# Finer-grained weight loads around the hand-over from the early ring to the paired ring: more halved early chunks, and separate chunk loads in the first step of each five-expert turn

A Trainium2 kernel in raw Bass, reviewed for correctness before it was run.

## The reference

~~~python
import jax, jax.numpy as jnp
from jax import lax
import numpy as np
D_MODEL = 1024
BATCH = 1
SEQ = 256
DEPTH = 1
CHUNK = 64
Q_BLOCK = 128
EPS = 1e-6
D_ATTN = D_MODEL // 2
HEAD_DIM = 64
N_HEADS = D_ATTN // HEAD_DIM
N_IDX_HEADS = 4
IDX_DIM = 64
TOPK_MAX = 256
D_POOL = D_MODEL // 2
POOL_WINDOWS = (2, 4, 8, 16)
N_POOL_GROUPS = len(POOL_WINDOWS)
POOL_GROUP_DIM = D_POOL // N_POOL_GROUPS
N_BRANCH = 2
N_EXPERTS = 32
TOP_K_EXPERTS = 4
D_EXPERT = D_MODEL
SWIGLU_LIMIT = 7.0
SWIGLU_ALPHA = 1.702
_WIDTHS = (D_ATTN, D_ATTN, D_ATTN, N_IDX_HEADS * IDX_DIM, IDX_DIM, N_IDX_HEADS, D_POOL, N_BRANCH * D_MODEL)
D_IN_PROJ = sum(_WIDTHS)
SPLIT_OFFSETS = tuple(int(v) for v in np.cumsum(_WIDTHS)[:-1])
kernel_name = "hybrid_dsa_pool_moe_block"
def _rmsnorm(x, g):
    xf = x.astype(jnp.float32)
    xf = xf * lax.rsqrt(jnp.mean(xf * xf, axis=-1, keepdims=True) + EPS)
    return (xf * g.astype(jnp.float32)).astype(x.dtype)
def _gather_rows(kb, ib):
    return kb[ib]
def _dsa_attention(q, k, v, iq, ik, iw, q_norm_g, k_norm_g):
    B_, S_ = q.shape[0], q.shape[1]
    L = S_
    topk = min(TOPK_MAX, L // 4)
    n_blocks = S_ // Q_BLOCK
    q = _rmsnorm(q, q_norm_g)
    k = _rmsnorm(k, k_norm_g)
    scale = HEAD_DIM ** -0.5
    idx_scale = IDX_DIM ** -0.5
    iw = iw.astype(jnp.float32) * (N_IDX_HEADS ** -0.5)
    key_pos = jnp.arange(S_)
    def to_blocks(a):
        return jnp.swapaxes(a.reshape((B_, n_blocks, Q_BLOCK) + a.shape[2:]), 0, 1)
    def one_block(args):
        qb, iqb, iwb, blk = args
        t = blk * Q_BLOCK + jnp.arange(Q_BLOCK)
        limit = (t // CHUNK + 1) * CHUNK
        admissible = key_pos[None, :] < limit[:, None]
        dots = jnp.einsum('bthd,bsd->bths', iqb, ik).astype(jnp.float32) * idx_scale
        score = jnp.einsum('bths,bth->bts', jax.nn.relu(dots), iwb)
        score = jnp.where(admissible[None], score, -jnp.inf)
        _, sel = lax.top_k(score, topk)
        valid = sel < limit[None, :, None]
        ksel = jax.vmap(_gather_rows)(k, sel)
        vsel = jax.vmap(_gather_rows)(v, sel)
        logits = jnp.einsum('bthd,btkhd->bhtk', qb, ksel).astype(jnp.float32) * scale
        logits = jnp.where(valid[:, None], logits, -jnp.inf)
        p = jax.nn.softmax(logits, axis=-1)
        return jnp.einsum('bhtk,btkhd->bthd', p.astype(vsel.dtype), vsel)
    out = lax.map(one_block, (to_blocks(q), to_blocks(iq), to_blocks(iw), jnp.arange(n_blocks)))
    out = jnp.swapaxes(out, 0, 1).reshape(B_, S_, N_HEADS * HEAD_DIM)
    return out
def _pool_mixer(u, pool_w, pool_b, pool_scale):
    B_, S_, _ = u.shape
    uf = u.astype(jnp.float32)
    csum = jnp.concatenate([jnp.zeros((B_, 1, D_POOL), jnp.float32), jnp.cumsum(uf, axis=1)], axis=1)
    t = jnp.arange(S_)
    groups = []
    for g, w in enumerate(POOL_WINDOWS):
        sl = slice(g * POOL_GROUP_DIM, (g + 1) * POOL_GROUP_DIM)
        lo = jnp.maximum(t + 1 - w, 0)
        cnt = (t + 1 - lo).astype(jnp.float32)
        c = csum[:, :, sl]
        mean = (c[:, 1:] - jnp.take(c, lo, axis=1)) / cnt[None, :, None]
        groups.append(mean - uf[:, :, sl])
    y = jnp.stack(groups, axis=2).astype(u.dtype)
    y = jnp.einsum('bsgc,gcd->bsgd', y, pool_w).reshape(B_, S_, D_POOL)
    return (y + pool_b) * pool_scale
def _moe(h, router_w, router_b, w1, b1, w2, b2):
    B_, S_, D_ = h.shape
    tok = h.reshape(-1, D_)
    logits = (tok @ router_w).astype(jnp.float32) + router_b.astype(jnp.float32)
    topv, topi = lax.top_k(logits, TOP_K_EXPERTS)
    topw = jax.nn.softmax(topv, axis=-1)
    combine = jnp.sum(jax.nn.one_hot(topi, N_EXPERTS, dtype=jnp.float32) * topw[..., None], axis=1)
    out = jnp.zeros(tok.shape, jnp.float32)
    for e in range(N_EXPERTS):
        gu = tok @ w1[e] + b1[e]
        gate = jnp.minimum(gu[:, :D_EXPERT], SWIGLU_LIMIT)
        lin = jnp.clip(gu[:, D_EXPERT:], -SWIGLU_LIMIT, SWIGLU_LIMIT)
        act = (lin + 1) * gate * jax.nn.sigmoid(SWIGLU_ALPHA * gate)
        out = out + combine[:, e:e + 1] * (act @ w2[e] + b2[e])
    return out.reshape(B_, S_, D_).astype(h.dtype)
def setup_inputs(seed: int = 0) -> dict:
    key = jax.random.key(seed)
    ks = jax.random.split(key, 20)
    f32 = jnp.float32
    nrm = lambda k, shape, s: jax.random.normal(k, shape, f32) * s
    return {
        "x": nrm(ks[0], (BATCH, SEQ, D_MODEL), 1.0),
        "attn_norm_g": 1.0 + nrm(ks[1], (DEPTH, D_MODEL), 0.05),
        "w_in": nrm(ks[2], (DEPTH, D_MODEL, D_IN_PROJ), D_MODEL ** -0.5),
        "q_norm_g": 1.0 + nrm(ks[3], (DEPTH, HEAD_DIM), 0.05),
        "k_norm_g": 1.0 + nrm(ks[4], (DEPTH, HEAD_DIM), 0.05),
        "pool_w": nrm(ks[5], (DEPTH, N_POOL_GROUPS, POOL_GROUP_DIM, POOL_GROUP_DIM), POOL_GROUP_DIM ** -0.5),
        "pool_b": nrm(ks[6], (DEPTH, D_POOL), 0.02),
        "pool_scale": 1.0 + nrm(ks[7], (DEPTH, D_POOL), 0.05),
        "w_branch_attn": nrm(ks[8], (DEPTH, D_ATTN, D_MODEL), D_ATTN ** -0.5),
        "w_branch_pool": nrm(ks[9], (DEPTH, D_POOL, D_MODEL), D_POOL ** -0.5),
        "w_out": nrm(ks[10], (DEPTH, D_MODEL, D_MODEL), D_MODEL ** -0.5),
        "ffn_norm_g": 1.0 + nrm(ks[11], (DEPTH, D_MODEL), 0.05),
        "router_w": nrm(ks[12], (DEPTH, D_MODEL, N_EXPERTS), D_MODEL ** -0.5),
        "router_b": nrm(ks[13], (DEPTH, N_EXPERTS), 0.01),
        "expert_w1": nrm(ks[14], (DEPTH, N_EXPERTS, D_MODEL, 2 * D_EXPERT), D_MODEL ** -0.5),
        "expert_b1": nrm(ks[15], (DEPTH, N_EXPERTS, 2 * D_EXPERT), 0.02),
        "expert_w2": nrm(ks[16], (DEPTH, N_EXPERTS, D_EXPERT, D_MODEL), D_EXPERT ** -0.5),
        "expert_b2": nrm(ks[17], (DEPTH, N_EXPERTS, D_MODEL), 0.02),
    }
def reference(x, attn_norm_g, w_in, q_norm_g, k_norm_g, pool_w, pool_b, pool_scale,
              w_branch_attn, w_branch_pool, w_out, ffn_norm_g, router_w, router_b,
              expert_w1, expert_b1, expert_w2, expert_b2):
    B_, S_, _ = x.shape
    for l in range(DEPTH):
        h = _rmsnorm(x, attn_norm_g[l])
        proj = h @ w_in[l]
        q, k, v, iq, ik, iw, u, gates = jnp.split(proj, SPLIT_OFFSETS, axis=-1)
        q = q.reshape(B_, S_, N_HEADS, HEAD_DIM)
        k = k.reshape(B_, S_, N_HEADS, HEAD_DIM)
        v = v.reshape(B_, S_, N_HEADS, HEAD_DIM)
        iq = iq.reshape(B_, S_, N_IDX_HEADS, IDX_DIM)
        y_attn = _dsa_attention(q, k, v, iq, ik, iw, q_norm_g[l], k_norm_g[l])
        y_pool = _pool_mixer(u, pool_w[l], pool_b[l], pool_scale[l])
        g_attn, g_pool = jnp.split(jax.nn.sigmoid(gates.astype(jnp.float32)), N_BRANCH, axis=-1)
        merged = g_attn * (y_attn @ w_branch_attn[l]) + g_pool * (y_pool @ w_branch_pool[l])
        x = x + merged.astype(x.dtype) @ w_out[l]
        h2 = _rmsnorm(x, ffn_norm_g[l])
        x = x + _moe(h2, router_w[l], router_b[l], expert_w1[l], expert_b1[l], expert_w2[l], expert_b2[l])
    return x
_drawn_inputs = setup_inputs
def setup_inputs(seed=0):
    import zlib
    import numpy as np
    out = dict(_drawn_inputs(seed))
    spreads = {}
    factors = {'q_norm_g': 4.13, 'k_norm_g': 3.072, 'expert_b1': 5.503, 'expert_b2': 6.362}
    for name, (base, spread) in spreads.items():
        noise = np.random.default_rng([zlib.crc32(name.encode()), seed]).standard_normal(out[name].shape)
        drawn = base * np.exp(spread * noise) if base else spread * noise
        out[name] = __import__('jax').numpy.asarray(drawn.astype(out[name].dtype))
    for name, factor in factors.items():
        out[name] = (out[name] * factor).astype(out[name].dtype)
    return out
~~~

## The kernel before

This version passed the check below.

Parts that the change does not touch are left out, as marked.

~~~python
from contextlib import ExitStack
import concourse.bass as bass
from concourse import mybir
F32 = mybir.dt.float32
I32 = mybir.dt.int32
ALU = mybir.AluOpType
ACT = mybir.ActivationFunctionType
AX_X = mybir.AxisListType.X
P = 128
BANK = 512
EPS = 1e-6
CHUNK = 64
TOPK_MAX = 256
POOL_WINDOWS = (2, 4, 8, 16)
SWIGLU_LIMIT = 7.0
SWIGLU_ALPHA = 1.702
TOP_EXPERTS = 4
NOT_SELECTED = -1.0e30
INADMISSIBLE = -1.0e38
TAKEN = -3.0e38
SLOTS = 64
FIRST_SLOTS = 64
def block_kernel(nc, x, attn_norm_g, w_in, q_norm_g, k_norm_g, pool_w, pool_b, pool_scale,
                 w_branch_attn, w_branch_pool, w_out, ffn_norm_g, router_w, router_b,
                 expert_w1, expert_b1, expert_w2, expert_b2, out):
    _, T, D = x.shape
    HD = q_norm_g.shape[1]
    DA = w_branch_attn.shape[1]
    H = DA // HD
    G = len(POOL_WINDOWS)
    E = router_w.shape[2]
    FE = expert_w2.shape[2]
    IH, ID = 4, 64
    TT = T // P
    KD = D // P
    KA = DA // P
    TOPK = min(TOPK_MAX, T // 4)
    KEYS = [P * (tt + 1) for tt in range(TT)]
    KEY_AT = [0, KEYS[0]]
    KEYS_ALL = sum(KEYS)
    COL_IQ = 3 * DA
    COL_IK = COL_IQ + IH * ID
    COL_IW = COL_IK + ID
    COL_U = COL_IW + IH
    COL_G = COL_U + DA
    W_IDX = COL_U - COL_IQ
    assert T == 2 * P and D == 1024 and DA == BANK and HD == 64 and FE == D and E == 32
    assert P % CHUNK == 0 and 2 * CHUNK == P and TOPK == CHUNK
    (B_IDX, B_K, B_Q, B_V, B_U, B_G0) = range(6)
    B_WA, B_WP, B_WO = B_G0 + 4, B_G0 + 5, B_G0 + 6
    N_BLOCKS = B_WO + 2
    POSITIONS = 6
    RING = 10
    EXTRA = RING
    CHUNK_N = 4096
    W1_ROWS, W2_ROWS = CHUNK_N // (2 * FE), CHUNK_N // D
    W1_CHUNKS, W2_CHUNKS = KD // W1_ROWS, KD // W2_ROWS
    CHUNKS = E * (W1_CHUNKS + W2_CHUNKS)
    SLOT_ORDER = (4, 5, 6, 7, 0, 1, 3, 2, 8, EXTRA, 9)
    BLOCK_PLACE = (9, 5, 6, 0, 1, 8)
    SUMS, GATES, PROBS, HIDDEN = 2, 3, 4, 7
    PAIRS = ((6, 7), (0, 1), (2, 3), (8, 9), (4, 5))
    EXTRA_LAST = 20
    HALVED = (2, 8, 9, 10, 11, 12, 13, 15, 16, 20)
    LATE = 2
    with ExitStack() as ctx:
        def sb(name, shape, dt=F32):
            return ctx.enter_context(nc.sbuf_tensor(name, shape, dt))
        def sem(name):
            return ctx.enter_context(nc.semaphore(name))
        ring = sb("ring", [P, RING, CHUNK_N])
        def scratch(slot, at, size):
            flat = ring[:, :, :].rearrange("p s n -> p (s n)")
            base = slot * CHUNK_N + at
            return flat[:, base:base + size]
        hT = scratch(HIDDEN, 0, KD * T).rearrange("p (k t) -> p k t", k=KD)
        hS = scratch(HIDDEN, KD * T, 2 * KD * P).rearrange("p (s k t) -> p s k t", s=4, k=KD // 2)
        wide_t = [scratch(SUMS, 2048 * i, 2048).rearrange("p (k n) -> p k n", k=KD // 2) for i in range(2)]
        branch_t = [[scratch(SUMS, 2048 * b + 1024 * i, 1024).rearrange("p (k n) -> p k n", k=KA // 2) for i in range(2)]
                    for b in range(2)]
        gates = scratch(GATES, 0, TT * 2 * D).rearrange("p (a n) -> p a n", a=TT)
        iqT = scratch(GATES, 0, 2 * T).rearrange("p (b t) -> p b t", b=2)
        ikT = scratch(GATES, 512, T)
        relu = scratch(GATES, 768, IH * KEYS_ALL).rearrange("p (h n) -> p h n", h=IH)
        score = scratch(GATES, 2304, KEYS_ALL)
        iwT = score[0:IH, 0:T]
        qT = scratch(GATES, CHUNK_N - KA * T, KA * T).rearrange("p (k t) -> p k t", k=KA)
        probs = [scratch(PROBS, H * KEY_AT[tt], H * KEYS[tt]).rearrange("p (h n) -> p h n", h=H) for tt in range(TT)]
        kT = scratch(PROBS, H * KEYS_ALL, KA * T).rearrange("p (k t) -> p k t", k=KA)
        probsT_early, probsT_late = scratch(PROBS, H * KEYS_ALL, 2 * BANK), scratch(PROBS, 0, 2 * BANK)
        xs = sb("xs", [P, TT, D])
        xn = sb("xn", [P, TT, D])
        work = sb("work", [P, 9, BANK])
        diffT, pooledT, v = (work[:, 1:3], work[:, 3:5], work[:, 5:7])
        squares = [work[:, i] for i in (1, 2, 5, 6)]
        diffT = diffT.rearrange("p a (b t) -> p (a b) t", b=2)
        pooledT = pooledT.rearrange("p a (b t) -> p (a b) t", b=2)
        kn, qn, u = (xn[:, i, :].rearrange("p (a n) -> p a n", a=TT) for i in (0, 1, 0))
        uT = xn[:, 1, :].rearrange("p (g t) -> p g t", g=G)
        sumT = xn[:, 0, :].rearrange("p (g t) -> p g t", g=G)
        attnT = xn[:, 0, :].rearrange("p (k t) -> p k t", k=KA)
        attnS = xn[:, 1, :].rearrange("p (s k t) -> p s k t", s=4, k=KA // 2)
        pooledS = work[:, 1:3, :].rearrange("p a n -> p (a n)").rearrange("p (s k t) -> p s k t", s=4, k=KA // 2)
        mergedT = xn[:, :, :].rearrange("p a (k t) -> p (a k) t", t=T)
        mergedS = work[:, 1:5, :].rearrange("p s (k t) -> p s k t", t=P)
        x1T = work[:, 1:5].rearrange("p a (b t) -> p a b t", b=4)
        hTe, gate_e, sig_e, lin_e, actT_e = (work[:, i] for i in range(5))
        rows_e, out_e, act_e = hTe, lin_e, gate_e
        extra_slot = (work[:, 5:9, :].rearrange("p a n -> p (a n)"), xn[:, :, :].rearrange("p a n -> p (a n)"))
        late_half = x1T.rearrange("p a b t -> p (a b t)")
        putT_last, actT_last, out_last = work[:, 5, 0:TT * P], work[:, 6], work[:, 7]
        act_last = work[:, 8]
        g2_rows = work[0:KD // W1_ROWS, 4, 0:W1_ROWS * P]
        pick = sb("pick", [P, TT, SLOTS])
        put = sb("put", [P, TT, 2 * SLOTS])
        putT = sb("putT", [P, TT * P])
        bias_pick = sb("bias_pick", [P, SLOTS])
        mod_e = sb("mod_e", [P, E])
        b1_rows = sb("b1_rows", [P, BANK])
        ident = sb("ident", [P, P])
        ones = sb("ones", [P, P])
        before = sb("before", [P, P])
        slot_id = sb("slot_id", [P, 2 * SLOTS])
        b2_rows = sb("b2_rows", [P, BANK])
        kept1, kept2, kept5 = work[:, 0], work[:, 7], b2_rows[:, :]
        rw = sb("rw", [P, KD, E])
        rb = sb("rb", [P, E])
        unselected = work[:, 3, 0:KEYS_ALL]
        inv_row = put[:, :, :].rearrange("p a n -> p (a n)")
        gain_rows = pick[0:8, :, :].rearrange("p a n -> p (a n)")
        vec_rows = putT[0:10, 0:P]
# ... lines 132 to 154 left out
        bank = [ctx.enter_context(nc.psum_tensor(f"bank{i}", [P, BANK], F32)) for i in range(8)]
# ... lines 156 to 161 left out
        b2_in = sem("b2_in")
        chunk_in = [sem(f"chunk_in{i}") for i in range(RING + 1)]
        HALVES, THIRDS = ((0, 2), (2, 4)), ((0, 2), (2, 3), (3, 4))
        TAIL = {(E - 2, 1): HALVES, (E - 1, 0): HALVES, (E - 1, 1): THIRDS}
        tail_parts = [(e, c, i) for (e, c), parts in TAIL.items() for i in range(len(parts))]
        part_in = [sem(f"part_in{i}") for i in range(len(tail_parts))]
        def tail_in(e, c, i):
            return part_in[tail_parts.index((e, c, i))]
        chunk_used, half_used = sem("chunk_used"), sem("half_used")
        first_gathered, first_hT = sem("first_gathered"), sem("first_hT")
        names = """gain_in idx_late consts inv_ok ident_ok vec_row_ok vec_ps vec_ok x_ss x_rms x_inv inv_diag inv_ps inv_row xT_ps hT_dve hT_act
# ... lines 173 to 179 left out
        dve_step, act_step, pool_step = sem("dve_step"), sem("act_step"), sem("pool_step")
        pick_ok, gathered, hTe_ok, gemm1, gate_ok, sig_ok, glu_ok = (
            sem(n) for n in "pick_ok gathered hTe_ok gemm1 gate_ok sig_ok glu_ok".split())
        put_ok, put_ps, put_sb, actT_ps, actT_sb, gemm2, out_ok, lin_ok, rows_ok, rowsT_ps = (
            sem(n) for n in "put_ok put_ps put_sb actT_ps actT_sb gemm2 out_ok lin_ok rows_ok rowsT_ps".split())
        acc_done = sem("acc_done")
        f_w, f_pick, f_ps, f_hT, f_g1, f_gate, f_sig, f_lin, f_half, f_glu, f_actT, f_actTs, f_g2, f_out, f_ids, f_rows, f_rowsT = (
# ... lines 187 to 208 left out
            return stats[:, 0, 3 * TT + tt:3 * TT + tt + 1]
        def eps_heads(tt):
            return stats[:, 1, 2 * TT + 2 + tt:2 * TT + 3 + tt]
        def logit_ps(tt, h):
            if tt == 0:
                return bank[4 + h % 2][:, (h // 2) * P:(h // 2 + 1) * P]
            return bank[(6 if h % 2 == 0 else 0) + h // 4][:, (h // 2 % 2) * T:(h // 2 % 2 + 1) * T]
        def prob(tt, h):
            return probs[tt][:, h, :]
        def probT(j):
            return (probsT_late if j in (2, 3) else probsT_early)[:, j % 2 * BANK:(j % 2 + 1) * BANK]
        def quarters(w, rows, cols):
            return [w[:, r * rows:(r + 1) * rows, c * cols:(c + 1) * cols] for r in range(2) for c in range(2)]
        (KQ, VU, GA, GP, WA, WP, WO) = range(7)
        PIECES = 6
        PIECE_BANKS = ((0, 1, 7), (2, 3, 6), (2, 3, 4), (5, 4, 3), (2, 6, 7), (5, 3, 4), (0, 1, 2))
        def piece_weights(p):
            if p < WA or p == WO:
                pair = ((B_K, B_Q), (B_V, B_U), (B_G0, B_G0 + 1), (B_G0 + 2, B_G0 + 3), (), (), (B_WO, B_WO + 1))[p]
                lo, hi = (block_w(i, BANK) for i in pair)
                return lo[:, 0:KD // 2, :], hi[:, 0:KD // 2, :], lo[:, KD // 2:KD, :], hi[:, KD // 2:KD, :]
            return quarters(block_w(B_WA + p - WA, D, KA), KA // 2, BANK)
        def piece_tokens(p):
            a11, a21, a12, a22 = quarters(hT if p < WA else (attnT, pooledT, mergedT)[p - WA], (KA if p in (WA, WP) else KD) // 2, P)
            return a11, a12, a21, a22
        def piece_sums(p):
            if p == WO:
                return [mergedS[:, i] for i in (0, 1, 3, 2)], wide_t
            a, t = (hS, wide_t) if p < WA else ((attnS, pooledS)[p - WA], branch_t[p - WA])
            return [a[:, i] for i in range(4)], t
        PRODUCTS = [(p, n) for p in (KQ, VU) for n in (1, 2, 5, 6, 3, 7, 4)] + [
            (GA, n) for n in (5, 1, 2, 6, 3, 7, 4)] + [(GP, n) for n in (1, 5, 2, 6, 3, 7, 4)] + [
            (WA, n) for n in (1, 5, 2, 6, 3, 7)] + [(WP, 1), (WA, 4)] + [(WP, n) for n in (5, 2, 6, 3, 7, 4)] + [
            (WO, n) for n in (1, 2, 5, 6, 3, 7)]
        WEIGHT_SUMS = ((KQ, 1), (KQ, 2), (KQ, 3), (KQ, 4), (GA, 1), (GA, 2), (GA, 3), (GP, 1), (GA, 4), (GP, 2), (GP, 3), (WA, 1), (WA, 2),
                       (GP, 4), (WP, 1), (WP, 2), (WA, 3), (WP, 3), (WA, 4), (WO, 1), (WP, 4), (WO, 2), (WO, 3), (WO, 4))
        EARLY_SUMS = ((VU, 1), (VU, 2), (VU, 3), (VU, 4))
        KEPT = [(p, n) for p in range(PIECES) for n in ((5, 1, 6) if p == GA else (1, 5, 6))]
        LAST_BANK = {KQ: 7, VU: 3}
        def product_made(p, n):
            return s["product_ps"], PRODUCTS.index((p, n)) + 1
        def weight_summed(p, i):
            if (p, i) in EARLY_SUMS:
                return s["early_sum"], EARLY_SUMS.index((p, i)) + 1
            return s["weight_sum"], WEIGHT_SUMS.index((p, i)) + 1
        def weight_terms(p, i):
            b11, b12, b21, b22 = piece_weights(p)
            t1, t2 = piece_sums(p)[1]
            return ((t1, b12, b11), (t2, b22, t1), (b12, b22, b12), (b21, b21, t2))[i - 1]
        def kept(p, n):
            return s["kept_sb"], KEPT.index((p, n)) + 1
        def gate_cols(p, half):
            return slice((p - GA) * D + half * BANK, (p - GA) * D + (half + 1) * BANK)
        PROB_JOBS = [[(0, 4 * j + i, 0) for i in range(4)] for j in range(2)] + [
            [(1, 2 * j + i // 2, i % 2) for i in range(4)] for j in range(4)]
        PROB_AT = {u: BANK * j + P * i for j, job in enumerate(PROB_JOBS) for i, u in enumerate(job)}
        def w1_chunk(e, c):
            return c if e == 0 else W1_CHUNKS + (e - 1) * (W1_CHUNKS + W2_CHUNKS) + c
        def w2_chunk(e, c):
            at = (e + 1) * (W1_CHUNKS + W2_CHUNKS) - W2_CHUNKS
            return at + c if e == E - 1 else at + W1_CHUNKS + c
        W1_LAST = [w1_chunk(e, W1_CHUNKS - 1) for e in range(E)]
        W2_LAST = [w2_chunk(e, W2_CHUNKS - 1) for e in range(E)]
        TURN = 5
        W1_WIDE, W2_WIDE = TURN + 1, TURN
        PAIRED = range(w1_chunk(W1_WIDE, 0), w1_chunk(E - 1, 0))
        APART = [w2_chunk(e, 0) // 2 for e in range(2 * TURN - 1, E - 2, TURN)]
        SLOT, LANDED, LANDED_AT, counts = [], [], [], [0] * (RING + 1)
        for n in range(CHUNKS):
            if n in PAIRED:
                two = PAIRS[(n - PAIRED.start) // 2 % len(PAIRS)]
                at = n % 2 if n // 2 in APART else 0
                SLOT.append(two[n % 2])
                LANDED_AT.append(two[at])
                counts[two[at]] += 16 if at == n % 2 else 0
            else:
                SLOT.append(SLOT_ORDER[n % (RING + 1)] if n <= EXTRA_LAST + RING else SLOT[n - RING])
                LANDED_AT.append(SLOT[n])
                counts[SLOT[n]] += 32 if n in HALVED else 16
            LANDED.append(counts[LANDED_AT[n]])
        def before_it(n):
            return n - RING - 1 if n <= EXTRA_LAST + RING else n - RING
        def ring_halves(slot):
            return [ring[:, slot, h * CHUNK_N // 2:(h + 1) * CHUNK_N // 2] for h in range(2)]
        def chunk_halves(n):
            if SLOT[n] == EXTRA:
                return extra_slot
            if n == LATE:
                return ring_halves(SLOT[LATE])[0], late_half
            if RING < n <= RING + 1 + LATE:
                freed = [ring_halves(SLOT[LATE])[1]] + [half for m in range(LATE) for half in ring_halves(SLOT[m])]
                freed.append(ring_halves(SLOT[LATE])[0])
                return freed[2 * (n - RING - 1):2 * (n - RING)]
            return ring_halves(SLOT[n])
        def chunk_slot(n):
            assert SLOT[n] != EXTRA and n != LATE and not RING < n <= RING + 1 + LATE
            return ring[:, SLOT[n], :]
        def chunk_landed(n):
            return chunk_in[LANDED_AT[n]], LANDED[n]
        def pair_slot(n):
            assert n in PAIRED and n // 2 not in APART and SLOT[n] + 1 == SLOT[n + 1]
            return ring[:, SLOT[n]:SLOT[n] + 2, :].rearrange("p s n -> p (s n)")
        TURN_CHUNKS = TURN * (W1_CHUNKS + W2_CHUNKS)
        assert TURN_CHUNKS % RING == 0 and (E - 2) % TURN == 0
        def chunk_at(i, n):
            return chunk_halves(n), (chunk_in[LANDED_AT[n]], i * (LANDED[n + TURN_CHUNKS] - LANDED[n]) + LANDED[n])
        def w1_dram(e, c):
            rows = W1_ROWS * P
            return expert_w1[0][bass.ds(e, 1), c * rows:(c + 1) * rows, :].rearrange("a (p k) n -> p (a k n)", p=P)
        def w2_dram(e, c):
            rows = W2_ROWS * P
            return expert_w2[0][bass.ds(e, 1), c * rows:(c + 1) * rows, :].rearrange("a (p k) n -> p (a k n)", p=P)
        def w1_wide(e, b):
            rows = 2 * W1_ROWS * P
            return expert_w1[0][bass.ds(e, 1), b * rows:(b + 1) * rows, :].rearrange("a (p k) n -> p (a k n)", p=P)
        def w2_wide(e):
            return expert_w2[0][bass.ds(e, 1), :, :].rearrange("a (p k) n -> p (a k n)", p=P)
        def every(ap, step, j):
            at = j // step * step * P
            return ap[:, at:at + step * P].rearrange("p (n k) -> p k n", k=step)[:, j % step, :]
        def pairs(ap, h):
            return ap[:, :].rearrange("p (n k) -> p n k", k=KD)[:, :, KD // 2 * h:KD // 2 * (h + 1)]
        PASSES = -(-(T - FIRST_SLOTS) // SLOTS)
        PASS_DMAS = W1_CHUNKS + W2_CHUNKS
        def gather(pe, tt):
            for half in range(2):
                mm = pe.matmul(ps_gather[SLOTS * half:SLOTS * (half + 1), :], pick[:, tt, :],
                               xs[:, tt, half * BANK:(half + 1) * BANK], start=(tt == 0), stop=(tt == TT - 1))
            return mm
        def gather_first(pe, tt, half, blocks=range(4)):
            for j in blocks:
                mm = pe.matmul(first_ps[half][:, j * SLOTS:(j + 1) * SLOTS], every(xs[:, tt, :], W1_ROWS, 4 * half + j), pick[:, tt, :],
                               start=(tt == 0 and j == 0), stop=(tt == TT - 1), skip_group_check=True)
            return mm
        def transpose_rows(pe, step=W1_ROWS):
# ... lines 344 to 419 left out
        def _(sp):
# ... lines 421 to 436 left out
                elif i == B_WP:
                    dst, src = block_w(i, D, KA), w_branch_pool[0]
                else:
                    half = i - B_WO
                    dst, src = block_w(i, BANK), w_out[0][:, half * BANK:(half + 1) * BANK]
                if i >= POSITIONS:
                    used(i - POSITIONS)
                src = src.rearrange("(k p) n -> p k n", p=P)
                if i == B_IDX:
                    sp.dma_start(dst[:, 0:KD // 2, :], src[:, 0:KD // 2, :]).then_inc(block_in[i % POSITIONS], 16)
                    sp.dma_start(dst[:, KD // 2:KD, :], src[:, KD // 2:KD, :]).then_inc(s["idx_late"], 16)
                else:
                    sp.dma_start(dst, src).then_inc(block_in[i % POSITIONS], 16)
            def load_w1(e, c):
                n = w1_chunk(e, c)
                sp.dma_start(chunk_slot(n), w1_dram(e, c)).then_inc(chunk_in[SLOT[n]], 16)
            def load_w2(e, c):
                n = w2_chunk(e, c)
                sp.dma_start(chunk_slot(n), w2_dram(e, c)).then_inc(chunk_in[SLOT[n]], 16)
            def load_half(n, src, half):
                sp.dma_start(chunk_halves(n)[half], src[:, half * CHUNK_N // 2:(half + 1) * CHUNK_N // 2]).then_inc(chunk_in[SLOT[n]], 16)
            for i in range(N_BLOCKS):
                load_block(i)
            sp.wait_ge(s["attn_ps"], TT)
            load_w1(0, 0)
            used(B_G0 + 3)
            load_w1(0, 1)
            load_half(w1_chunk(0, LATE), w1_dram(0, LATE), 0)
            load_w1(0, 3)
            used(B_WA)
            load_w1(1, 0)
            sp.wait_ge(*chunk_landed(0))
            load_half(RING + 1, w1_dram(2, 1), 0)
            used(B_WP)
            load_w1(1, 1)
            sp.wait_ge(s["mT_ps"], 2 * TT)
            load_half(w2_chunk(0, 1), w2_dram(0, 1), 0)
            load_w1(1, 2)
            sp.wait_ge(*product_made(WO, 1))
            load_half(w2_chunk(0, 0), w2_dram(0, 0), 0)
            sp.wait_ge(*product_made(WO, 6))
            sp.wait_ge(*weight_summed(WO, 4))
            load_w1(1, 3)
            sp.wait_ge(*product_made(WO, 3))
            load_half(w1_chunk(2, 0), w1_dram(2, 0), 1)
            sp.wait_ge(*product_made(WO, 7))
            load_half(w1_chunk(2, 0), w1_dram(2, 0), 0)
            sp.wait_ge(s["out_ps"], 2)
            load_half(w2_chunk(0, 0), w2_dram(0, 0), 1)
            load_half(w2_chunk(0, 1), w2_dram(0, 1), 1)
            sp.wait_ge(s["logits2_ps"], TT)
            load_half(w1_chunk(0, LATE), w1_dram(0, LATE), 1)
            def chunk_of(n):
                if n < W1_CHUNKS:
                    return True, 0, n
                e, c = (n - W1_CHUNKS) // (W1_CHUNKS + W2_CHUNKS), (n - W1_CHUNKS) % (W1_CHUNKS + W2_CHUNKS)
                return (True, e + 1, c) if c < W1_CHUNKS else (False, e, c - W1_CHUNKS)
            def wait_used(n):
                is_w1, e, c = chunk_of(n)
                if c == (W1_CHUNKS if is_w1 else W2_CHUNKS) - 1:
                    sp.wait_ge(gemm1 if is_w1 else gemm2, e + 1)
                else:
                    sp.wait_ge(chunk_used, (4 * e - 1 if is_w1 and e else 4 * e + (0 if is_w1 else 6)) + c + 1)
            def load_early(n):
                is_w1, e, c = chunk_of(n)
                src = w1_dram(e, c) if is_w1 else w2_dram(e, c)
                if n in HALVED:
                    sp.wait_ge(half_used, before_it(n) + 1)
                    sp.dma_start(chunk_halves(n)[0], src[:, 0:CHUNK_N // 2]).then_inc(chunk_in[SLOT[n]], 16)
                    wait_used(before_it(n))
                    sp.dma_start(chunk_halves(n)[1], src[:, CHUNK_N // 2:CHUNK_N]).then_inc(chunk_in[SLOT[n]], 16)
                else:
                    if n - 2 * (RING + 1) in range(LATE):
                        sp.wait_ge(half_used, before_it(n) + 2)
                    else:
                        wait_used(before_it(n))
                    sp.dma_start(chunk_slot(n), src).then_inc(chunk_in[SLOT[n]], 16)
            def load_shifted():
                for n in range(RING + 1, RING + 2 + LATE):
                    src = w1_dram(2, n - w1_chunk(2, 0))
                    if n > RING + 1:
                        wait_used(n - RING - 2)
                        sp.wait_ge(*chunk_landed(n - RING - 1))
                        sp.dma_start(chunk_halves(n)[0], src[:, 0:CHUNK_N // 2]).then_inc(chunk_in[SLOT[n]], 16)
                    sp.wait_ge(half_used, n - RING)
                    sp.dma_start(chunk_halves(n)[1], src[:, CHUNK_N // 2:CHUNK_N]).then_inc(chunk_in[SLOT[n]], 16)
            def load_pair(n, src):
                sp.dma_start(pair_slot(n), src).then_inc(chunk_in[LANDED_AT[n]], 16)
            def load_last(n, src, half):
                sp.dma_start(chunk_slot(n), src[:, half * CHUNK_N:(half + 1) * CHUNK_N]).then_inc(chunk_in[LANDED_AT[n]], 16)
            def load_step(i, j):
                e = i * TURN + j
                sp.wait_ge(gemm1, e)
                load_pair(w1_chunk(j + 1, 0), w1_wide(e + 1, 0))
                sp.wait_ge(gemm2, e - 1)
                load_pair(w1_chunk(j + 1, 2), w1_wide(e + 1, 1))
                n, src = w2_chunk(j, 0), w2_wide(e)
                if n // 2 in APART:
                    for c in range(W2_CHUNKS):
                        sp.wait_ge(chunk_used, e * 4 + c)
                        load_last(n + c, src, c)
                else:
                    sp.wait_ge(chunk_used, e * 4 + 1)
                    load_pair(n, src)
            load_shifted()
            for n in range(RING + 2 + LATE, w1_chunk(TURN + 1, 0)):
                load_early(n)
            with sp.Fori(0, (E - 2) // TURN - 1) as i:
                for j in range(TURN):
                    load_step(i, TURN + j)
            def load_last_w1(e, c):
                load_last(w1_chunk(e, c), w1_wide(e, c // 2), c % 2)
            def load_tail(e, c):
                src = w2_wide(e)[:, c * CHUNK_N:(c + 1) * CHUNK_N]
                for i, (a, b) in enumerate(TAIL[e, c]):
                    sp.dma_start(chunk_slot(w2_chunk(e, c))[:, a * D:b * D], src[:, a * D:b * D]).then_inc(tail_in(e, c, i), 16)
            e = E - 2
            sp.wait_ge(chunk_used, e * 4 - 2)
            load_last_w1(e + 1, 0)
            sp.wait_ge(gemm1, e)
            load_last_w1(e + 1, 1)
            sp.wait_ge(chunk_used, e * 4 - 1)
            load_last_w1(e + 1, 2)
            sp.wait_ge(gemm2, e - 1)
            load_last_w1(e + 1, 3)
            sp.wait_ge(chunk_used, e * 4)
            load_last(w2_chunk(e, 0), w2_wide(e), 0)
            sp.wait_ge(chunk_used, e * 4 + 1)
            load_tail(e, 1)
            sp.wait_ge(chunk_used, e * 4 + 2)
            load_tail(e + 1, 0)
            sp.wait_ge(gemm1, e + 1)
            load_tail(e + 1, 1)
            sp.wait_ge(s["most_ok"], 1)
            most_reg = sp.value_load(most_i[0:1, 0:1], min_val=0, max_val=T)
            with sp.If(most_reg > FIRST_SLOTS):
                with sp.Fori(0, PASSES) as r:
                    with sp.Fori(0, E) as e:
                        sp.wait_ge(acc_done, (r * E + e) * (2 * TT) + 2 * TT)
                        for c in range(W1_CHUNKS):
                            sp.dma_start(ring[:, c, :], w1_dram(e, c)).then_inc(f_w, 16)
                        for c in range(W2_CHUNKS):
                            sp.dma_start(ring[:, W1_CHUNKS + c, :], w2_dram(e, c)).then_inc(f_w, 16)
            for tt in range(TT):
                cols = slice(tt * BANK, (tt + 1) * BANK)
                sp.wait_ge(s["result_dve"], tt + 1)
                sp.dma_start(out[0, tt * P:(tt + 1) * P, cols], xs[:, tt, cols]).then_inc(s["stored"], 16)
            sp.wait_ge(s["stored"], 16 * 2 * TT)
        @block.gpsimd
        def _(pool):
            chain = Chain(pool, pool_step)
            chain.link(nc.gpsimd.memset(ident[:, :], 0.0))
            nc.gpsimd.affine_select(out=ident[:, :], in_=ident[:, :], compare_op=ALU.not_equal, fill=1.0,
                                    base=0, pattern=[[-1, P]], channel_multiplier=1).then_inc(s["ident_ok"], 1)
            chain.link(nc.gpsimd.memset(ones[:, :], 1.0))
            nc.gpsimd.affine_select(out=before[:, :], in_=ones[:, :], compare_op=ALU.is_gt, fill=0.0,
                                    base=0, pattern=[[1, P]], channel_multiplier=-1).then_inc(s["consts"], 1)
            nc.gpsimd.iota(slot_id[:, :], [[0, 2], [1, SLOTS]], base=1, channel_multiplier=0,
                           allow_small_or_imprecise_dtypes=True).then_inc(s["consts"], 1)
            chain.link(nc.gpsimd.iota(inv_count[:, :, :], [[0, G], [1, 16]], base=1, channel_multiplier=0,
                                      allow_small_or_imprecise_dtypes=True))
            for g, w in enumerate(POOL_WINDOWS):
                nc.gpsimd.tensor_scalar_min(inv_count[:, g, :], inv_count[:, g, :], float(w)).then_inc(s["consts"], 1)
# ... lines 600 to 632 left out
        def _(act):
# ... lines 634 to 833 left out
            def out_out(e):
                act.wait_ge(gemm2, e + 1)
                act.wait_ge(glu_ok, e + 2)
                nc.scalar.copy(out_e, ps_out[:, :]).then_inc(out_ok, 1)
# ... lines 838 to 844 left out
            def expert(e, wide):
# ... lines 846 to 849 left out
                putT_out(e + 1)
            for e in range(TURN):
                expert(e, e + 1 >= W2_WIDE)
            with act.Fori(0, (E - 2) // TURN - 1) as i:
                for j in range(TURN):
                    expert(i * TURN + TURN + j, True)
            for h in range(2):
                act.wait_ge(gate_ok, E + h)
# ... lines 858 to 863 left out
            out_out(E - 2)
            act.wait_ge(gemm2, E)
            nc.scalar.copy(out_last, ps_gather[:, :]).then_inc(out_ok, 1)
            act.wait_ge(s["most_ok"], 1)
# ... lines 868 to 888 left out
        def _(dve):
# ... lines 890 to 1189 left out
            def glu(e, wide):
                dve.wait_ge(gemm1, e + 1)
                nc.vector.tensor_scalar(gate_e, ps_gate[:, :], SWIGLU_LIMIT, None, ALU.min).then_inc(gate_ok, 1)
                nc.vector.tensor_scalar(lin_e, ps_lin[:, :], SWIGLU_LIMIT, -SWIGLU_LIMIT, ALU.min, ALU.max).then_inc(lin_ok, 1)
# ... lines 1194 to 1204 left out
            def glu_last():
                for h in range(2):
                    dve.wait_ge(gemm1, E)
                    nc.vector.tensor_scalar(pairs(gate_e, h), pairs(ps_gate, h), SWIGLU_LIMIT, None, ALU.min).then_inc(gate_ok, 1)
                    nc.vector.tensor_scalar(pairs(lin_e, h), pairs(ps_lin, h), SWIGLU_LIMIT, -SWIGLU_LIMIT,
# ... lines 1210 to 1238 left out
            def expert(e, wide, gain_at, first=False):
# ... lines 1240 to 1245 left out
                next_put(e)
            for e in range(TURN):
                expert(e, e >= W2_WIDE, V_G2, e == 0)
            with dve.Fori(0, (E - 2) // TURN - 1) as i:
                for j in range(TURN):
                    expert(i * TURN + TURN + j, True, V_G2W)
            glu(E - 2, True)
            following(E - 2, V_G2W)
# ... lines 1254 to 1285 left out
        def _(pe):
# ... lines 1287 to 1324 left out
            def product(p, n, part=0, parts=1):
# ... lines 1326 to 1332 left out
                K = a.shape[1]
# ... lines 1334 to 1639 left out
            def up_early(w, c):
                up(pe, w, c, range(0, 1)).then_inc(half_used, 1)
                return up(pe, w, c, range(1, W1_ROWS))
            def down_early(w, c):
                down(pe, w, c, range(0, W2_ROWS // 2)).then_inc(half_used, 1)
                return down(pe, w, c, range(W2_ROWS // 2, W2_ROWS))
            def up_whole(w, c):
# ... lines 1647 to 1649 left out
            def up_first():
                pe.wait_ge(first_hT, 1)
                for c in range(W1_CHUNKS):
                    w, landed = chunk_at(0, w1_chunk(0, c))
                    pe.wait_ge(*landed)
                    if c == 2:
                        pe.wait_ge(hTe_ok, 1)
                    mm = up_early(w, c)
                    if c < W1_CHUNKS - 1:
                        mm.then_inc(chunk_used, 1)
                mm.then_inc(gemm1, 1)
            def up_expert(i, j, up_chunk, first=False):
                e = i * TURN + j
                if not first:
                    pe.wait_ge(s["bias_ok"], e + 1)
# ... lines 1665 to 1667 left out
                for c in range(W1_CHUNKS):
                    w, landed = chunk_at(i, w1_chunk(j, c))
                    pe.wait_ge(*landed)
                    mm = up_chunk(w, c)
                    if c < W1_CHUNKS - 1:
                        mm.then_inc(chunk_used, 1)
                mm.then_inc(gemm1, 1)
            def up_last():
                pe.wait_ge(s["bias_ok"], E)
# ... lines 1677 to 1679 left out
                for c in range(W1_CHUNKS):
                    w, landed = chunk_halves(w1_chunk(E - 1, c)), chunk_landed(w1_chunk(E - 1, c))
                    pe.wait_ge(*landed)
                    mm = up_whole(w, c)
                mm.then_inc(gemm1, 1)
            def down_expert(i, j, down_chunk):
                e = i * TURN + j
                pe.wait_ge(actT_sb, e + 1)
                pe.wait_ge(put_sb, e + 1)
                for c in range(W2_CHUNKS):
                    w, landed = chunk_at(i, w2_chunk(j, c))
                    pe.wait_ge(*landed)
                    mm = down_chunk(w, c)
                    if c < W2_CHUNKS - 1:
                        mm.then_inc(chunk_used, 1)
                mm.then_inc(gemm2, 1)
            def down_tail(e, c, ps, actT):
                for i, (a, b) in enumerate(TAIL[e, c]):
                    pe.wait_ge(tail_in(e, c, i), 16)
                    mm = down(pe, chunk_halves(w2_chunk(e, c)), c, range(a, b), ps, actT, True)
                return mm
            def gather_expert(e):
# ... lines 1702 to 1724 left out
            def step(i, j, up_chunk, down_chunk, act_wide, rows_wide, first=False):
                e = i * TURN + j
                up_expert(i, j + 1, up_chunk, first)
                if first:
# ... lines 1729 to 1739 left out
                transpose_put_expert(e + 1)
            for j in range(TURN):
                step(0, j, up_early, down_early, j + 1 >= W2_WIDE, j + 2 >= W1_WIDE, j == 0)
                if j in (1, 2):
                    add_x1(j)
            with pe.Fori(0, (E - 2) // TURN - 1) as i:
                for j in range(TURN):
                    step(i, TURN + j, up_whole, down_wide, True, True)
            up_last()
            pe.wait_ge(put_ok, E)
            transpose_put(pe, ps_gather).then_inc(put_ps, 1)
            pe.wait_ge(actT_sb, E - 1)
            pe.wait_ge(put_sb, E - 1)
            pe.wait_ge(*chunk_landed(w2_chunk(E - 2, 0)))
            down(pe, chunk_halves(w2_chunk(E - 2, 0)), 0, wide=True)
            for h in range(2):
                pe.wait_ge(glu_ok, E + h)
                transpose_act_wide(pe, range(2 * h, 2 * h + 2), (ps_gate, ps_lin)[h], act_last).then_inc(actT_ps, 1)
            down_tail(E - 2, 1, ps_out, actT_e).then_inc(gemm2, 1)
            pe.wait_ge(put_sb, E)
            pe.wait_ge(actT_sb, E + 1)
            down_tail(E - 1, 0, ps_gather, actT_last)
            pe.wait_ge(out_ok, E - 1)
            scatter(pe, None, range(0, 1))
            down_tail(E - 1, 1, ps_gather, actT_last).then_inc(gemm2, 1)
            scatter(pe, None, range(1, 2))
            pe.wait_ge(out_ok, E)
# ... lines 1767 to 1792 left out
_INS = ["x", "attn_norm_g", "w_in", "q_norm_g", "k_norm_g", "pool_w", "pool_b", "pool_scale", "w_branch_attn",
        "w_branch_pool", "w_out", "ffn_norm_g", "router_w", "router_b", "expert_w1", "expert_b1", "expert_w2",
        "expert_b2"]
_OUTS = [((1, 256, 1024), "float32")]
def kernel(**inputs):
# ... lines 1798 to 1803 left out
    for name in _INS:
        a = _np.ascontiguousarray(inputs[name])
        arrays[f"in_{name}_dram"] = a
        args.append(nc.dram_tensor(f"in_{name}_dram", a.shape, _mybir.dt.from_np(a.dtype), kind="ExternalInput").ap())
    for i, (shape, dtype) in enumerate(_OUTS):
        dt = _mybir.dt.from_np(_np.dtype(dtype))
        args.append(nc.dram_tensor(f"out_{i}_dram", shape, dt, kind="ExternalOutput").ap())
# ... lines 1811 to 1814 left out
~~~

## The change

The expert weight stream should start each load as soon as the part of the ring it overwrites is free. Chunks 21, 22 and 23 become halved loads, with their own wait order for the two chunks that follow the shifted layout. In the first step of every turn, the two w1 pairs and the w2 pair are split into single-chunk loads, each with its own wait and its own landing semaphore, as the last step's w2 and the tail already do. The `APART` list carries the split into the landed counts that the tensor engine waits on.

~~~diff
--- before.py
+++ after.py
@@ -60,9 +60,9 @@
     BLOCK_PLACE = (9, 5, 6, 0, 1, 8)
     SUMS, GATES, PROBS, HIDDEN = 2, 3, 4, 7
     PAIRS = ((6, 7), (0, 1), (2, 3), (8, 9), (4, 5))
     EXTRA_LAST = 20
-    HALVED = (2, 8, 9, 10, 11, 12, 13, 15, 16, 20)
+    HALVED = (2, 8, 9, 10, 11, 12, 13, 15, 16, 20, 21, 22, 23)
     LATE = 2
     with ExitStack() as ctx:
         def sb(name, shape, dt=F32):
             return ctx.enter_context(nc.sbuf_tensor(name, shape, dt))
@@ -272,8 +272,10 @@
         TURN = 5
         W1_WIDE, W2_WIDE = TURN + 1, TURN
         PAIRED = range(w1_chunk(W1_WIDE, 0), w1_chunk(E - 1, 0))
         APART = [w2_chunk(e, 0) // 2 for e in range(2 * TURN - 1, E - 2, TURN)]
+        APART += [w1_chunk(e, c) // 2 for e in range(TURN + 1, E - 1, TURN) for c in (0, 2)]
+        APART += [w2_chunk(e, 0) // 2 for e in range(TURN, E - 2, TURN)]
         SLOT, LANDED, LANDED_AT, counts = [], [], [], [0] * (RING + 1)
         for n in range(CHUNKS):
             if n in PAIRED:
                 two = PAIRS[(n - PAIRED.start) // 2 % len(PAIRS)]
@@ -500,17 +502,21 @@
             def load_early(n):
                 is_w1, e, c = chunk_of(n)
                 src = w1_dram(e, c) if is_w1 else w2_dram(e, c)
                 if n in HALVED:
-                    sp.wait_ge(half_used, before_it(n) + 1)
+                    shifted = n - 2 * (RING + 1) in range(LATE)
+                    if shifted:
+                        wait_used(before_it(n))
+                    else:
+                        sp.wait_ge(half_used, before_it(n) + 1)
                     sp.dma_start(chunk_halves(n)[0], src[:, 0:CHUNK_N // 2]).then_inc(chunk_in[SLOT[n]], 16)
-                    wait_used(before_it(n))
-                    sp.dma_start(chunk_halves(n)[1], src[:, CHUNK_N // 2:CHUNK_N]).then_inc(chunk_in[SLOT[n]], 16)
-                else:
-                    if n - 2 * (RING + 1) in range(LATE):
+                    if shifted:
                         sp.wait_ge(half_used, before_it(n) + 2)
                     else:
                         wait_used(before_it(n))
+                    sp.dma_start(chunk_halves(n)[1], src[:, CHUNK_N // 2:CHUNK_N]).then_inc(chunk_in[SLOT[n]], 16)
+                else:
+                    wait_used(before_it(n))
                     sp.dma_start(chunk_slot(n), src).then_inc(chunk_in[SLOT[n]], 16)
             def load_shifted():
                 for n in range(RING + 1, RING + 2 + LATE):
                     src = w1_dram(2, n - w1_chunk(2, 0))
@@ -525,12 +531,22 @@
             def load_last(n, src, half):
                 sp.dma_start(chunk_slot(n), src[:, half * CHUNK_N:(half + 1) * CHUNK_N]).then_inc(chunk_in[LANDED_AT[n]], 16)
             def load_step(i, j):
                 e = i * TURN + j
-                sp.wait_ge(gemm1, e)
-                load_pair(w1_chunk(j + 1, 0), w1_wide(e + 1, 0))
-                sp.wait_ge(gemm2, e - 1)
-                load_pair(w1_chunk(j + 1, 2), w1_wide(e + 1, 1))
+                if w1_chunk(j + 1, 0) // 2 in APART:
+                    sp.wait_ge(chunk_used, e * 4 - 2)
+                    load_last(w1_chunk(j + 1, 0), w1_wide(e + 1, 0), 0)
+                    sp.wait_ge(gemm1, e)
+                    load_last(w1_chunk(j + 1, 1), w1_wide(e + 1, 0), 1)
+                    sp.wait_ge(chunk_used, e * 4 - 1)
+                    load_last(w1_chunk(j + 1, 2), w1_wide(e + 1, 1), 0)
+                    sp.wait_ge(gemm2, e - 1)
+                    load_last(w1_chunk(j + 1, 3), w1_wide(e + 1, 1), 1)
+                else:
+                    sp.wait_ge(gemm1, e)
+                    load_pair(w1_chunk(j + 1, 0), w1_wide(e + 1, 0))
+                    sp.wait_ge(gemm2, e - 1)
+                    load_pair(w1_chunk(j + 1, 2), w1_wide(e + 1, 1))
                 n, src = w2_chunk(j, 0), w2_wide(e)
                 if n // 2 in APART:
                     for c in range(W2_CHUNKS):
                         sp.wait_ge(chunk_used, e * 4 + c)
~~~

## The check

The check is the build for the chip, then a run in the instruction-level simulator with its race detector on. The run must end, and the outputs must be finite and agree with the reference within bounds. The ways it can end:

A. it passes
B. a data race: two accesses to the same memory (SBUF, PSUM or DRAM) that nothing orders, a PSUM bank conflict among them
C. a semaphore race: a wait that different increments can meet, or an increment or clear that is not ordered with a wait and can change what the wait sees
D. deadlock or hang: instructions wait on each other for ever, whether the build finds the cycle, the simulator stops, or the run times out
E. NaN or inf turns up in an output or on the way
F. wrong values: finite, but they differ from the reference by more than the check allows
G. a read of memory that was never written or still holds another tile's data, or an access out of bounds
H. the build refuses the kernel: no space, an operand or instruction that the hardware rules do not allow, or a check of the builder such as low-precision accumulation
I. the chip stops the program with an error

## The review, before the run

**Chunk numbering.** `w1_chunk(e, c)` is 6e−2+c for e ≥ 1, and `w2_chunk(e, c)` is 6e+8+c for e < 31. The consumer order on PE is up(e+1), then down(e). `chunk_used` reaches 4e+c once w1(e, c) is used (c < 3, 1 ≤ e ≤ 30), and 4e+7 once w2(e, 0) is used (e ≤ 29). `half_used` reaches n+1 after the first half of chunk n.

**Halved chunks 21 to 23.**
- Chunk 21 goes to slot 9 after chunk 10. It waits for `half_used` 11, then `chunk_used` 8. Both are right.
- Chunk 22 fills slot 4. Its first half held the second half of chunk 11, covered by `wait_used(11)`, which is `chunk_used` 9. Its second half held the first half of chunk 12, covered by `half_used` 13.
- Chunk 23 fills slot 5 the same way, with `chunk_used` 10 and `half_used` 14.
- `counts` adds 32 for each, matching two DMAs of 16. The previous chunk on each semaphore has been consumed before the first new DMA.
- Every wait is met by chunks already issued, so SP cannot block PE here.

**Landed counts in the loop.** The new `APART` entries repeat every five experts: w1 for 6, 11, …, 26 and w2 for 5, 10, …, 25. `LANDED_AT` is therefore periodic over `TURN_CHUNKS`, and the step `LANDED[n + TURN_CHUNKS] - LANDED[n]` is constant. `load_pair` is never reached for an apart pair, so the assert in `pair_slot` holds.

**Separate w1 loads, trip i = 0, e = 5.**
- w1(6,0) goes to slot 6 over chunk 24, which is w1(4,2): `chunk_used` 18, correct.
- w1(6,1) goes to slot 7 over chunk 25: `gemm1` 5, correct.
- w1(6,2) goes to slot 0 over chunk 26, which is w2(3,0): `chunk_used` 19, correct.
- w1(6,3) goes to slot 1 over chunk 27: `gemm2` 4, correct.

**Separate w2 load, trip i = 0, e = 5 (least trust).** The branch runs `sp.wait_ge(chunk_used, e * 4 + c)` and then `load_last(n + c, src, c)`. It assumes w2(e, c) replaces w1(e, c) in the same slot.

In the paired ring that is true. w1(5,0) and w1(5,1) are still placed by `SLOT_ORDER = (4, 5, 6, 7, 0, 1, 3, 2, 8, EXTRA, 9)`, which lists 3 before 2. Chunk 28, w1(5,0), has 28 % 11 = 6 and sits in slot 3. Chunk 29, w1(5,1), has 29 % 11 = 7 and sits in slot 2. The pair for w2(5) is `(2, 3)`, so w2(5,0) goes to slot 2 and w2(5,1) to slot 3.

For c = 0, SP waits only for `chunk_used` 20, meaning w1(5,0) in slot 3 is done. It then writes w2(5,0) into slot 2, where w1(5,1) has not been released; that needs 21. No earlier SP wait covers it: `gemm2 >= 4` is down(3), which precedes up(5) on PE. The old paired load waited for `e * 4 + 1` = 21 and was safe.

PE's matmuls on chunk 29 and the new DMA thus touch the same bytes unordered. Even chunk 29's own DMA need not have landed. The Trainium skill (DMA: Bandwidth & Descriptors) says that only a completion semaphore orders two DMAs.

A semaphore fault follows from it. Chunk 29 waits for `chunk_in[2]` at 48, and w2(5,0) increments that same semaphore towards 64 with no order against the wait. The conflicting memory write comes before those completion increments, so the data race should be reported first.

**Later trips.** For e = 10, w1(10,0) is in slot 2 and w2(10,0) follows it there. The fault is confined to the first trip.

**Tail and numerics.** The tail waits are unchanged, and its counts follow from `counts`. No arithmetic, shape or PSUM use changes.

Chances: A 5%, B 76%, C 13%, D 1%, E 0%, F 3%, G 1%, H 1%, I 0%.

Forecast: B

## The result

The version failed with a data race.

~~~text
RaceCondition: Single-core race (core 0)
WRITE(ring) without proper synchronization with prior op READ(ring) which is PE instruction #750, but this WRITE is only synchronized with PE instructions through #749. The current op is SDMA packets on HWDGE queue of SP (qSPDynamicHW) engines 0,1,2,3,4,5,6,7,8,9,10,11,12,13,14,15 (#67 on engine 0).
Prior Instruction I-2847 :  PE Matmult wait:S[chunk_in2]>=48 out=[dt.float32@bank4_set:[[512, 64], [1, 512]]] in=[dt.float32@ring_set+8192:[[40960, 128], [1, 512]], dt.float32@work_set+256:[[4608, 128], [1, 64]]] start_tensor_calc=False stop_tensor_calc=False tile_size=(128, 64) tile_position=(0, 0) 
Current Instruction I-216 :  SP DMACopy out=[dt.float32@ring_set+8192:[[40960, 128], [1, 4096]], R64[SP_bcreg0_lo:SP_bcreg0_hi]] in=[dt.float32@in_expert_w2_dram_set:R[SP_tmp_214][[8192, 128], [1, 4096]], R64[SP_bcreg0_lo:SP_bcreg0_hi]] queue=qSPDynamicHW mode=Copy oob_is_err=True cce_op=AluOpType.bypass single_packet=False ant_dge_precooked=True  update:S[chunk_in2]+=16
~~~

## The repair

A later version passed the same check. Against the failing version:

~~~diff
--- before.py
+++ after.py
@@ -268,19 +268,18 @@
             at = (e + 1) * (W1_CHUNKS + W2_CHUNKS) - W2_CHUNKS
             return at + c if e == E - 1 else at + W1_CHUNKS + c
         W1_LAST = [w1_chunk(e, W1_CHUNKS - 1) for e in range(E)]
         W2_LAST = [w2_chunk(e, W2_CHUNKS - 1) for e in range(E)]
         TURN = 5
         W1_WIDE, W2_WIDE = TURN + 1, TURN
         PAIRED = range(w1_chunk(W1_WIDE, 0), w1_chunk(E - 1, 0))
         APART = [w2_chunk(e, 0) // 2 for e in range(2 * TURN - 1, E - 2, TURN)]
         APART += [w1_chunk(e, c) // 2 for e in range(TURN + 1, E - 1, TURN) for c in (0, 2)]
-        APART += [w2_chunk(e, 0) // 2 for e in range(TURN, E - 2, TURN)]
         SLOT, LANDED, LANDED_AT, counts = [], [], [], [0] * (RING + 1)
         for n in range(CHUNKS):
             if n in PAIRED:
                 two = PAIRS[(n - PAIRED.start) // 2 % len(PAIRS)]
                 at = n % 2 if n // 2 in APART else 0
                 SLOT.append(two[n % 2])
                 LANDED_AT.append(two[at])
                 counts[two[at]] += 16 if at == n % 2 else 0
             else:
~~~

## Why

**The lines.** The fault comes from `APART += [w2_chunk(e, 0) // 2 for e in range(TURN, E - 2, TURN)]`. That line sends the first step of every loop trip into the existing branch that runs `sp.wait_ge(chunk_used, e * 4 + c)` and then `load_last(n + c, src, c)`. The branch is right only if whatever w2(e, c) overwrites is released by that count; it assumes that w1(e, c) held the slot.

**The slots at e = 5, the first loop trip.**
- `w2_chunk(5, 0)` is 38. It is the third pair counted from `PAIRED.start` = 34, so it gets `(2, 3)`: w2(5,0) goes to slot 2 and w2(5,1) to slot 3.
- w1(5,0) is chunk 28 and w1(5,1) is chunk 29. Both lie below 34 and are at most `EXTRA_LAST + RING` = 30, so `SLOT_ORDER` places them. 28 % 11 = 6 gives slot 3, and 29 % 11 = 7 gives slot 2.
- The two halves are therefore crossed. Slot 2 is free only when w1(5,1) is done.

**The counts.** PE makes 3 `chunk_used` increments in the first up projection and 4 in each step, so it stands at 19 after the steps for experts 0 to 3. The next up projection raises it to 20 after w1(5,0) and to 21 after w1(5,1). For c = 0, SP waits for 20 and then writes slot 2. Its earlier waits in that step are `chunk_used` 18 and 19, `gemm1` 5 and `gemm2` 4. All of them are met by PE work that precedes the up projection of expert 5, so none covers chunk 29.

**The message.** Slot 2 starts at 2 × 4096 = 8192 floats, and both accesses name `ring_set+8192`. The PE matmul waits for `S[chunk_in2]>=48`. Slot 2 held chunks 7, 18 and 29 at 16 each, so 48 belongs to chunk 29. The SP copy reads `in_expert_w2_dram_set` and increments `chunk_in2`, so it is the load of w2(5,0). "only synchronized with PE instructions through #749" fits a release by the last matmul of chunk 28, with #750 the first matmul of chunk 29.

**Before the change.** The pair was loaded whole after `sp.wait_ge(chunk_used, e * 4 + 1)`, which is 21. By then both w1 chunks had been consumed, so the crossing did not matter.

**The repair.** It removes that one `APART` line. Chunk pair 38 falls back to the `else` branch: it waits for 21, and `load_pair` fills slots 2 and 3 together. `LANDED` and `LANDED_AT` follow from `APART`, so both w2(5) chunks are again tracked on `chunk_in[2]`. This restores the missing order, so it is a cure and not a silencing. The price is that w2 in the first step of later turns is no longer split. There the slots do match: w1(10,0), chunk 58, and w2(10,0), chunk 68, both use slot 2. Those trips would not have raced on this ground (not run).

**Unrelated lines.** The three new `HALVED` entries, the reworked `load_early` and the split w1 loads in `load_step` all remain in the version that passed. They played no part.

**Not settled.** By the code, the write is also unordered with the DMA that loaded chunk 29. The wait for 48 could also be fed by the increments of w2(5,0). The run stopped at the read conflict and shows neither.

## On a chip

Yes, it could do harm: w2 rows of expert 5 may overwrite w1 rows that the tensor engine has not finished reading, giving wrong values with no error, depending on timing. The missing order is in the code; the Trainium skill (Trainium Architecture — The Big Picture) calls unsynchronised concurrent access to the same memory a real hazard. No chip run is shown.

## The review in hindsight

The review forecast B and named the exact conflict that the tool reported: w2(5,0) into slot 2 while chunk 29 is still being read, with the wait at 20 where 21 is needed, and `chunk_in[2]` at 48.

The deciding step was to write down the branch's assumption, that "w2(e, c) replaces w1(e, c) in the same slot", and test it at the first loop trip. There the two w1 chunks are still placed by `SLOT_ORDER`, with 3 before 2. The review then went through the earlier SP waits and found that none covered chunk 29. It also checked e = 10 and confined the fault to the first trip.

Its further claim of a semaphore fault on `chunk_in[2]` is sound by the code but not shown by the run. It rightly ranked that behind the data race. One sentence is loose: for chunk 21 the first new DMA waits only for the first half of chunk 10 to be used, not for all of it, but PE has by then passed its wait for the whole of chunk 10, so nothing follows from it.

## What to carry to other kernels

When one wait for a whole buffer is split into a wait per part, list for each part which earlier data held that exact slot, and check that the part's wait reaches the count that releases that data. A coarse wait can hide a crossed order that the finer waits expose. Do this at the first trip of a steady loop with real slot numbers, since the previous contents may come from a different placement rule than in later trips. A branch that is right for one step of a turn is not thereby right for another.
